# A change to a kernel

A Trainium2 kernel in Tile for eight cores. Each change is traced through the code before it is run; then its result is given, and at the end why.

## The inputs

From the reference program:

~~~python
D_MODEL = 1024
BATCH = 1
SEQ = 512
DEPTH = 2
GRID_W = 64
CTX_LEN = 256
D_MIX = D_MODEL
D_FOURIER = D_MIX // 2
FOURIER_GROUPS = 8
FOURIER_GW = D_FOURIER // FOURIER_GROUPS
D_MLSTM = D_MIX - D_FOURIER
MLSTM_HEADS = 4
MLSTM_HD = D_MLSTM // MLSTM_HEADS
N_GATE = 4 * MLSTM_HEADS
D_IN = D_FOURIER + 2 * D_MLSTM + N_GATE
CONV_K = 3
CHUNK = 128
D_FF = 2816
N_MOD = 9
FFN_RES = 0.5
EPS = 1e-6
kernel_name = "hybrid_fourier_mlstm_macaron_dit"
_drawn_inputs = setup_float32
def setup_float32(seed: int = 0) -> dict:
    key = jax.random.key(0)
    ks = jax.random.split(key, 20)
    nrm = lambda k, shape, s: jax.random.normal(k, shape, jnp.float32) * s
    forget_bias = jnp.linspace(3.0, 6.0, MLSTM_HEADS, dtype=jnp.float32)
    gb = nrm(ks[14], (DEPTH, 4, MLSTM_HEADS), 0.1)
    gb = gb + jnp.stack([jnp.zeros_like(forget_bias), forget_bias,
                         jnp.zeros_like(forget_bias), forget_bias])[None]
    return {
        "x": nrm(ks[0], (BATCH, SEQ, D_MODEL), 1.0),
        "c": nrm(ks[1], (BATCH, D_MODEL), 1.0),
        "ctx": nrm(ks[2], (BATCH, CTX_LEN, D_MODEL), 1.0),
        "c_ctx": nrm(ks[3], (D_MODEL,), 1.0),
        "w_ada": nrm(ks[4], (DEPTH, D_MODEL, N_MOD * D_MODEL), 0.5 * D_MODEL ** -0.5),
        "b_ada": nrm(ks[5], (DEPTH, N_MOD * D_MODEL), 0.02),
        "norm_w": 1.0 + nrm(ks[6], (DEPTH, 6, D_MODEL), 0.05),
        "w_ff_in": nrm(ks[7], (DEPTH, 2, D_MODEL, 2 * D_FF), D_MODEL ** -0.5),
        "w_ff_out": nrm(ks[8], (DEPTH, 2, D_FF, D_MODEL), D_FF ** -0.5),
        "w_in": nrm(ks[9], (DEPTH, D_MODEL, D_IN), D_MODEL ** -0.5),
        "w_fmix": nrm(ks[10], (DEPTH, FOURIER_GROUPS, FOURIER_GW, FOURIER_GW), FOURIER_GW ** -0.5),
        "conv_w": nrm(ks[11], (DEPTH, CONV_K, CONV_K, D_MLSTM), (CONV_K * CONV_K) ** -0.5),
        "conv_b": nrm(ks[12], (DEPTH, D_MLSTM), 0.02),
        "w_qkv": nrm(ks[13], (DEPTH, 3, MLSTM_HEADS, MLSTM_HD, MLSTM_HD), MLSTM_HD ** -0.5),
        "gate_b": gb,
        "mlstm_norm_w": 1.0 + nrm(ks[15], (DEPTH, D_MLSTM), 0.05),
        "w_out": nrm(ks[16], (DEPTH, D_MIX, D_MODEL), D_MIX ** -0.5),
    }
def setup_float32(seed=0):
    import zlib
    import numpy as np
    out = dict(_drawn_inputs(seed))
    spreads = {}
    factors = {'conv_b': 3.072, 'mlstm_norm_w': 4.469}
    for name, (base, spread) in spreads.items():
        noise = np.random.default_rng([zlib.crc32(name.encode()), seed]).standard_normal(out[name].shape)
        drawn = base * np.exp(spread * noise) if base else spread * noise
        out[name] = __import__('jax').numpy.asarray(drawn.astype(out[name].dtype))
    for name, factor in factors.items():
        out[name] = (out[name] * factor).astype(out[name].dtype)
    return out
def setup_inputs():
    return {k: jnp.asarray(v).astype(jnp.bfloat16) for k, v in setup_float32(0).items()}
~~~

## The kernel

This version passes the check below. Parts that the changes do not touch are left out, as marked.

~~~python
import numpy as np
import ml_dtypes
import concourse.bass as bass
from concourse import mybir
BF = mybir.dt.bfloat16
F32 = mybir.dt.float32
I32 = mybir.dt.int32
A = mybir.AluOpType
AF = mybir.ActivationFunctionType
GROUPS = [list(range(8))]
DBG = None
def input_shard_spec():
# ... lines 13 to 22 left out
def _bf(x):
    return np.ascontiguousarray(np.asarray(x, dtype=np.float32)).astype(ml_dtypes.bfloat16)
def _f32(x):
    return np.ascontiguousarray(np.asarray(x, dtype=np.float32))
def _tables():
    t = {}
    ident = np.eye(128)
    t["identb"] = _bf(ident)
    r = np.arange(128)
    t["msum"] = _f32((r[:, None] % 32) == (r[None, :] % 32))
    t["identf"] = _f32(ident)
    after_f = (r[:, None] > r[None, :]).astype(np.float32)
    after_b = (r[:, None] < r[None, :]).astype(np.float32)
    t["gf"] = _f32(np.stack([after_f, after_b, -np.ones((128, 128))], 1))
    for nm, n in (("x", 512), ("c", 256)):
        i = np.arange(n)
        ang = 2 * np.pi * ((i[:, None] * i[None, :]) % n) / n
        sc = 1.0 / np.sqrt(n * 64.0)
        t["cos" + nm] = _bf(np.cos(ang) * sc)
        t["nsin" + nm] = _bf(-np.sin(ang) * sc)
    i = np.arange(64)
    ang = 2 * np.pi * ((i[:, None] * i[None, :]) % 64) / 64
    t["cs64"] = _bf(np.concatenate([np.cos(ang), np.sin(ang)], 1))
    big = 1e30
    mf = np.where(r[:, None] <= r[None, :], 0.0, big)
    mb = np.where(r[:, None] >= r[None, :], 0.0, big)
    t["mask"] = _bf(np.concatenate([mf] * 4 + [mb] * 4, 1))
    rows = [[0, 1, 2, 3], [32, 33, 34, 35], [0, 1, 32, 33]]
    sel = np.zeros((128, 12))
    for b in range(3):
# ... lines 53 to 58 stand in the diff
        for g in range(4):
            ab[pid, 64 + g * 4 + pid // 2, 128 + g] = 1.0
            ab[pid, 96 + g * 4 + pid // 2, 128 + g] = 1.0
    t["abt"] = _bf(ab)
    selj = np.zeros((16, 8, 128))
# ... lines 64 to 69 left out
    t["selj"] = _bf(selj)
    selq = np.zeros((4, 128))
    for q in range(4):
        selq[q, q * 32:(q + 1) * 32] = 1.0
    t["selq"] = _bf(selq)
# ... lines 75 to 79 left out
class _Ev:
    def __init__(self):
        self.t = None
class _Driver:
    def __init__(self):
# ... lines 85 to 93 stand in the diff
        while self.tasks:
            best, soon = None, None
            for t in self.tasks:
                if t[4] is not None:
                    if t[4].t is None:
# ... lines 99 to 101 left out
                if t[2] <= self.now:
                    if best is None or (t[0], t[1]) < (best[0], best[1]):
                        best = t
                elif soon is None or t[2] < soon:
                    soon = t[2]
            if best is None:
                assert soon is not None, "stuck"
                self.now = soon
                continue
            with self.scope(best[5]):
                r = next(best[3], self)
            if r is self:
                self.tasks.remove(best)
                continue
            if r is None:
                continue
            if isinstance(r, _Ev):
                best[4] = r
                continue
            pe, lat = r[0], r[1]
# ... lines 122 to 128 stand in the diff
    with ExitStack() as ctx:
        ET = mybir.EngineType
        ctx.enter_context(tc.manual_schedule(engines={ET.PE, ET.SP, ET.Pool, ET.Activation}))
        _body(tc, nc, ins, outs, ctx)
def _body(tc, nc, ins, outs, ctx):
    one = ctx.enter_context(tc.sbuf_pool(name="one", bufs=1))
# ... lines 135 to 138 left out
    V, S, T, G = nc.vector, nc.scalar, nc.tensor, nc.gpsimd
# ... lines 140 to 142 left out
    D = _Driver()
    D.scope = nc.named_scope
# ... lines 145 to 147 left out
        def matmul(*a, **k):
            last_pe[0] = T.matmul(*a, **k)
        @staticmethod
        def transpose(*a, **k):
            last_pe[0] = T.transpose(*a, **k)
    P = PE
    def dump(name, ap, dtype=BF):
# ... lines 155 to 157 left out
        nc.sync.dma_start(out=d[tuple(slice(None) for _ in ap.shape)], in_=ap)
        DBG.append(name)
    def big():
        return pbig.tile([128, 512], F32, name="big", tag="big")
    def ms():
        return pms.tile([128, 512], F32, name="ms", tag="ms")
# ... lines 164 to 173 left out
    def table(name, shape, src=None, dtype=BF):
        t = nc.inline_tensor(tabs[name], name="tab_" + name)
        tl = one.tile(shape, dtype, name=name)
        ap = t[tuple(slice(None) for _ in tabs[name].shape)]
        load(tl[:], src(ap) if src else ap)
        return tl
    K = {}
    EV = {}
    def ev(*key):
        if key not in EV:
            EV[key] = _Ev()
        return EV[key]
# ... lines 186 to 189 left out
        return one.tile([128, 8, 256], BF, name="piece", tag="piece", bufs=RING)
# ... lines 191 to 202 left out
    def ld_small0():
# ... lines 204 to 206 left out
        K["identb"] = table("identb", [128, 128])
    def ld_x():
        x_own = K["x_own"] = one.tile([96, 1024], BF, name="x_own", tag="yn")
# ... lines 210 to 216 left out
    def ld_norm():
        K["msum"] = table("msum", [128, 128], dtype=F32)
        ld_nwr(0)
        K["selj"] = table("selj", [16, 8, 128])
        K["selq"] = table("selq", [4, 128])
    def ld_w1(l, f, part):
# ... lines 223 to 226 left out
        ks = slice(4 * (part // 2), 4 * (part // 2) + 4)
# ... lines 228 to 239 left out
    def ld_consts(i):
        if i == 0:
            K["cs64"] = table("cs64", [64, 128])
# ... lines 243 to 249 left out
        elif i == 1:
            wv = K["wv"] = one.tile([128, 2, 64], BF, name="wv")
            load(wv[:], ins["w_qkv"][:, 2, 0, :, :].rearrange("l c e -> c l e")[:, :, bass.ds((pid % 2) * 64, 64)])
            wqkv = K["wqkv"] = one.tile([128, 2, 2, 128], BF, name="wqkv")
            for l in range(2):
# ... lines 255 to 260 stand in the diff
            K["mask"] = table("mask", [128, 1024])
            K["sel"] = table("sel", [128, 24])
            hnw = K["hnw"] = one.tile([64, 2, 512], BF, name="hnw")
            for l in range(2):
                load(hnw[:, l, :], ins["mlstm_norm_w"][l, :].partition_broadcast(64))
        else:
            K["cosx"] = table("cosx", [128, 4, 512], lambda a: a.rearrange("(c p) n -> p c n", p=128))
            K["nsinx"] = table("nsinx", [128, 4, 512], lambda a: a.rearrange("(c p) n -> p c n", p=128))
    def ld_mix(l, i):
        src = ins["w_in"][l, :, :].rearrange("(k p) f -> p k f", p=128)
        if i == 0:
            wxm = one.tile([128, 8, 128], BF, name="wxm")
            load(wxm[:], src[:, :, bass.ds((pid // 2) * 128 + 512, 128)])
# ... lines 274 to 280 left out
            MIXW[l] = [wxm, wxfg, ab, [], []]
        elif i < 3:
            w = piece()
            load(w[:], src[:, :, 768 + i * 256:1024 + i * 256])
            MIXW[l][3].append(w)
        else:
# ... lines 287 to 289 left out
            MIXW[l][4].append(w)
    LEFT = {}
    def done(key, n):
        LEFT[key] = LEFT.get(key, n) - 1
        if LEFT[key] == 0:
            D.set(ev("free", key), 0)
    pieces = []
    def next_piece(key):
        pieces.append(key)
        i = len(pieces) - 1 - RING
        return [ev("free", pieces[i])] if i >= 0 else []
    def sev(key, lat=2500.0):
        D.set(ev(*key), lat)
    def loader():
# ... lines 304 to 308 left out
        def run(fn, e, t, waits=(), slow=1.0):
# ... lines 310 to 314 left out
            yield (0, t * 1000 * slow)
        yield from run(ld_small0, ("c",), .1)
        yield from run(lambda: load_ada(0, 0), ("ada", 0, 0), 1.6, next_piece(("ada", 0, 0)))
# ... lines 318 to 323 left out
        sl = 1.8
        def ada_(l, ms):
            for m in ms:
                yield from run(lambda m=m: load_ada(l, m), ("ada", l, m), 1.6, next_piece(("ada", l, m)), sl)
        def wz_(l):
            for i in (1, 2):
                yield from run(lambda i=i: ld_mix(l, i), ("z", l) if i == 2 else None, 1.6, next_piece(("z", l)), sl)
        def wo_(l):
            for i in (3, 4, 5, 6):
                yield from run(lambda i=i: ld_mix(l, i), ("wo", l) if i == 6 else None, 1.6, next_piece(("wo", l)), sl)
        def w12_(l, f, prev):
            for w in prev:
                yield ev("free", ("ffn",) + w)
            for r in w12(l, f):
                yield from run(*r, slow=sl)
        yield from ada_(0, (1, 2, 3, 4))
        yield from run(lambda: ld_consts(0), ("k", 0), .3, (), sl)
        yield from run(lambda: ld_mix(0, 0), ("mix", 0), 2.0, (), sl)
        yield from run(lambda: ld_consts(1), ("k", 1), .8, (), sl)
        yield from run(lambda: ld_consts(2), ("k", 2), 1.0, (), sl)
        yield from wz_(0)
        yield from run(lambda: ld_consts(3), ("k", 3), 2.4, (), sl)
        yield from wo_(0)
        yield from w12_(0, 1, [])
        yield from run(lambda: ld_nwr(1), None, .1, (), sl)
# ... lines 349 to 351 left out
        yield ev("free", ("proj", 0))
        yield from run(lambda: ld_mix(1, 0), ("mix", 1), 2.0, (), sl)
# ... lines 354 to 360 left out
    onesf64 = one.tile([64, 128], F32, name="onesf64")
    G.memset(onesf64[:], 1.0)
# ... lines 363 to 368 left out
    def gather(dst, src, pat, mode="repeat", stream=None):
        with tc.collective(replica_groups=GROUPS, shared_outs=[dst], sems=1, stream=stream) as cc:
            inc = cc.remote_dma_broadcast_einops(dst, src, remote_sem=cc.sems[0], **{mode: pat})
            cc.wait_inc(cc.sems[0], inc, acquire=[dst])
    def newton(v, n, parts):
# ... lines 374 to 376 left out
        V.tensor_scalar(out=y.bitcast(I32), in0=v.bitcast(I32), scalar1=1, scalar2=-1,
                        op0=A.logical_shift_right, op1=A.bitwise_xor)
        V.tensor_scalar_add_int(out=y.bitcast(I32), in0=y.bitcast(I32), scalar=MAGIC)
        for c in (-3.0, -12.0):
            if n == 1:
                V.scalar_tensor_tensor(out=t, in0=y, scalar=y, in1=v, op0=A.mult, op1=A.mult)
            else:
                V.tensor_tensor(out=t, in0=y, in1=y, op=A.mult)
                V.tensor_tensor(out=t, in0=t, in1=v, op=A.mult)
            V.scalar_tensor_tensor(out=y, in0=t, scalar=c, in1=y, op0=A.add, op1=A.mult)
        return y
    def rstd(src):
        junk = two.tile([128, 256], BF, name="junk")
        ssq = thr.tile([128, 1], F32, name="ssq")
        S.activation(junk[:], src, AF.Square, accum_out=ssq[:])
        yield (0, 800)
        p = ms()
        P.matmul(p[:, 0:1], lhsT=K["msum"][:], rhs=ssq[:], start=True, stop=True)
        v = thr.tile([128, 1], F32, name="var")
        V.tensor_scalar(out=v[:], in0=p[:, 0:1], scalar1=1.0 / 1024, scalar2=1e-6, op0=A.mult, op1=A.add)
# ... lines 397 to 399 left out
    def setup():
        yield ev("c")
        sc_rows = one.tile([16, 128], BF, name="sc_rows")
        S.activation(sc_rows[:], K["c_rows"][:], AF.Silu)
        yield (0, 2000)
        p = ms()
        pb = p[:].bitcast(BF)
        P.transpose(out=pb[:, 0:16], in_=sc_rows[:], identity=K["identb"][0:16, 0:16])
        sc = K["sc"] = one.tile([128, 16], BF, name="sc")
        V.tensor_copy(sc[:], pb[:, 0:16])
        D.set(ev("sc"), 300)
    def setup2():
        yield ev("x")
        for s in range(3):
# ... lines 414 to 416 left out
            D.set(ev("res", s), 600)
        yield ev("norm")
        make_nwB(0)
    def setup3():
        yield ev("k", 0)
        cwb = K["cwb"] = one.tile([128, 20], F32, name="cwb")
        p = ms()
        pb = p[:].bitcast(BF)
        P.transpose(out=pb[:, 0:20], in_=K["cw_rows"][:], identity=K["identb"][0:20, 0:20])
        V.tensor_copy(cwb[:], pb[:, 0:20])
        gbB = K["gbB"] = one.tile([128, 8], F32, name="gbB")
        V.tensor_copy(gbB[:], K["gb"][:])
        yield (100, 500)
        for l in range(2):
            diag = K["diag", l] = one.tile([128, 9, 128], BF, name=f"diag{l}")
            for t in range(9):
                V.tensor_scalar(out=diag[:, t, :], in0=K["identb"][:],
                                scalar1=cwb[:, l * 9 + t:l * 9 + t + 1], scalar2=None, op0=A.mult)
                yield (0, 500)
            yield ev("mix", l)
            ab = MIXW[l][2]
            p = ms()
            for j in range(2):
                P.matmul(p[0:64, j * 64:(j + 1) * 64], lhsT=K["cs64"][:, j * 64:(j + 1) * 64],
                         rhs=K["wf"][:, l, :], start=True, stop=True)
            V.tensor_copy(ab[0:64, 0:128], p[0:64, 0:128])
            yield (100, 500)
            D.set(ev("ab", l), 0)
    def make_nwB(l):
        t = one.tile([128, 6, 256], BF, name="nwB")
        nwB[l, 0] = t
        for j in range(0, 6, 2):
            p = ms()
            P.matmul(p[:], lhsT=K["selq"][:], rhs=K["nwr", l][:, j:j + 2, :], start=True, stop=True)
            S.mul(t[:, j, :], p[:, 0:256], 1.0 / 16)
            S.mul(t[:, j + 1, :], p[:, 256:512], 1.0 / 16 if j == 2 else 1.0 / 32)
    def ada(l, ms_list):
        for m in ms_list:
            yield ev("ada", l, m)
# ... lines 456 to 458 left out
        p = big()
        p2 = big() if 4 in ms_list else None
        def dst(i, m):
            return (p[32 * i:32 * i + 2, 0:256] if m < 4 else p2[0:2, 0:128]), 256 if m < 4 else 128
        for i, m in enumerate(ms_list):
            o, w = dst(i, m)
            P.matmul(o, lhsT=onesb[:, 0:2], rhs=bada[l][:, m * 256:m * 256 + w], start=True, stop=False,
                     tile_position=(0, 32 * i if m < 4 else 0))
        for k in range(8):
            for i, m in enumerate(ms_list):
                o, w = dst(i, m)
                P.matmul(o, lhsT=sc[:, k::8], rhs=wada[l, m][:, k, 0:w], start=False, stop=k == 7,
                         tile_position=(0, 32 * i if m < 4 else 0))
        for m in ms_list:
            done(("ada", l, m), 1)
# ... lines 474 to 479 left out
        gather(allm[:, 0:n], mod[:, 0:n], "R s f -> S (R s) f")
# ... lines 481 to 483 left out
        def put(m, ty, srcp, cols):
# ... lines 485 to 488 left out
            if m % 3 == 0:
                S.copy(d, srcp)
            elif m % 3 == 1:
                V.scalar_tensor_tensor(out=d, in0=srcp, scalar=1.0, in1=nwB[l, 0][:, 2 * sub, cols],
                                       op0=A.add, op1=A.mult)
            else:
                V.tensor_tensor(out=d, in0=srcp, in1=nwB[l, 0][:, 2 * sub + 1, cols], op=A.mult)
        selj = K["selj"]
        for i, m in enumerate(ms_list):
            if m < 4:
                for par in range(2):
                    p = ms()
# ... lines 501 to 503 left out
                    for ty in (1, 0):
                        put(2 * m + par, ty, p[:, ty * 256:(ty + 1) * 256], slice(0, 256))
                    D.set(ev("mod", l, 2 * m + par), 1000)
                    yield (270, 300)
            else:
                p = ms()
                for ty in range(2):
# ... lines 511 to 514 left out
                    put(8, ty, p[:, ty * 256:(ty + 1) * 256], slice(0, 256))
                D.set(ev("mod", l, 8), 1000)
# ... lines 517 to 519 left out
    def pre(s, l, sub):
# ... lines 521 to 526 left out
        V.scalar_tensor_tensor(out=t[:], in0=res[s][:], scalar=z, in1=MT[l, sub, ty][:, 1, :],
                               op0=A.mult, op1=A.mult)
        h = two.tile([128, 256], BF, name="h")
        V.tensor_tensor(out=h[:], in0=t[:], in1=MT[l, sub, ty][:, 0, :], op=A.add)
        yield (0, 900)
        p = ms()
# ... lines 533 to 536 left out
        for j in range(2):
            (S.copy if j else V.tensor_copy)(
                hT[:].rearrange("p (q j) t -> p j q t", j=2)[:, j],
                pb[:, j * 128:(j + 1) * 128].rearrange("p (q t) -> p q t", q=4))
        HT = one.tile([128, 8, 256], BF, name=f"HT{s}")
        yield (130, 500)
        gather(HT[:], hT[:].rearrange("p k t -> p (k t)"), "R p f -> S p R f", stream=f"s{s}")
        HTt[s] = HT[:].rearrange("p r (k i a) -> p k i r a", k=8, i=2)
        HOWN[s] = hT
        yield (0, 2500)
    def ffn(s, l, f, prio):
        yield (0, 0, prio)
        yield ev("w1", l, f)
        yield ev("w2", l, f)
        w1, w2, HT = W1[l, f], W2[l, f], HTt[s]
        act = two.tile([128, 3, 256], BF, name="act")
        for hc, (o, n) in enumerate(HID):
            p = big()
            for gu in range(2):
                for k in range(8):
                    P.matmul(p[0:n, gu * 256:(gu + 1) * 256], lhsT=w1[:, k, gu * 352 + o:gu * 352 + o + n],
                             rhs=HT[:, k], start=k == 0, stop=k == 7)
                if gu == 0:
                    if hc == 0 and ev("go").t is None:
                        D.set(ev("go"), 0)
                    yield (1050, 0)
            sg = two.tile([128, 256], BF, name="sg")
            S.activation(sg[0:n], p[0:n, 0:256], AF.Silu)
            V.tensor_tensor(out=act[0:n, hc], in0=sg[0:n], in1=p[0:n, 256:512], op=A.mult)
            yield (1050, 0 if hc < 2 else 700)
        Y = two.tile([128, 2, 1024], BF, name="Y")
        for half in range(2):
            for i in range(2):
                p = big()
# ... lines 571 to 573 left out
                (S.copy if i else V.tensor_copy)(Y[:, i, half * 512:(half + 1) * 512], p[:])
                yield (790, 0)
        done(("ffn", l, f), 2 if (l, f) == (1, 1) else 3)
        yield (0, 1000, prio - 1000)
        Z = one.tile([64, 8, 512], BF, name="Z")
        with tc.collective(replica_groups=GROUPS, shared_outs=[Z[:]], sems=1, stream=f"s{s}") as cc:
            t = 0
            for h in range(2):
                t += cc.remote_dma_broadcast_einops(
                    Z[32 * h:32 * h + 32], Y[:, :, h * 512:(h + 1) * 512], remote_sem=cc.sems[0],
                    rearrange="R (S a) i c -> S (i a) R c")
            cc.wait_inc(cc.sems[0], t, acquire=[Z[:]])
        yield (0, 3300)
        p = ms()
        for r in range(8):
            for q in range(4):
                h = q // 2
                P.matmul(p[32 * q:32 * q + 32, 0:256], lhsT=K["identb"][32 * h:32 * h + 32, 32 * h:32 * h + 32],
                         rhs=Z[32 * h:32 * h + 32, r, (q % 2) * 256:(q % 2 + 1) * 256], start=r == 0, stop=r == 7,
                         tile_position=(32 * h, 32 * q))
        yield (1050, 0)
        return p[:, 0:256]
    def post(s, l, sub, y):
# ... lines 597 to 601 left out
        V.scalar_tensor_tensor(out=u[:], in0=y, scalar=z, in1=MT[l, sub, ty][:, 2, :],
                               op0=A.mult, op1=A.mult)
        V.tensor_tensor(out=res[s][:], in0=res[s][:], in1=u[:], op=A.add)
# ... lines 605 to 610 left out
    def get_seg(l, g):
# ... lines 612 to 616 left out
        if g == "c":
            o.pad = one.tile([128, 258], BF, name="padc")
        else:
            o.pad = one.tile([128, 10, 66], BF, name="padx")
        V.memset(o.pad[:], 0.0)
        o.xmT = one.tile([128, n * 128], BF, name="xmT" + g)
        o.PQ = one.tile([128, n, 128], BF, name="PQ" + g)
        o.IG = one.tile([128, 64], F32, name="IG" + g)
        o.FG = one.tile([128, 64], F32, name="FG" + g)
        o.VE = one.tile([128, n, 65], BF, name="VE" + g)
        V.memset(o.IG[:], 0.0)
# ... lines 628 to 633 left out
    def proj(s, l):
        g = "c" if s == 0 else "x"
        yield ev("ab", l)
        yield ev("k", 1)
        wxm, wxfg, ab, _, _ = MIXW[l]
        o = get_seg(l, g)
        HT = HTt[s]
# ... lines 641 to 659 stand in the diff
            P.matmul(pv[:, i], lhsT=XF[:, i * 128:(i + 1) * 128], rhs=ab[:], start=True, stop=True)
        bs = o.n - 2 - j0
        for gi in range(4):
            t = (o.IG, o.FG)[gi % 2]
            b = K["gbB"][:, l * 4 + gi:l * 4 + gi + 1]
            if gi < 2:
# ... lines 666 to 671 stand in the diff
            c = j0 + i
            P.matmul(p[:, i * 64:(i + 1) * 64], lhsT=o.xmT[:, c * 128:(c + 1) * 128], rhs=K["wv"][:, l, :],
# ... lines 674 to 680 stand in the diff
        n = o.n
        YF = one.tile([128, n, 64], BF, name="YF" + g)
        cs, ns = (K["cosc"], K["nsinc"]) if g == "c" else (K["cosx"], K["nsinx"])
        p = ms()
        for i in range(n):
            m = 0
            for c in range(n):
                for tb, f0 in ((cs, 0), (ns, 64)):
                    P.matmul(p[:, i * 64:(i + 1) * 64], lhsT=tb[:, c, i * 128:(i + 1) * 128],
                             rhs=o.PQ[:, c, f0:f0 + 64], start=m == 0, stop=m == 2 * n - 1)
                    m += 1
        V.tensor_copy(YF[:], p[:, 0:n * 64].rearrange("p (c f) -> p c f", f=64))
        yield (66 * n * n, 400)
        YFg = one.tile([16 * n, 8, 64], BF, name="YFg" + g)
        gather(YFg[:], YF[:], "R (S a) c f -> S (c a) R f", "rearrange", stream="m" + g)
        o.yT = one.tile([128, 8, 16 * n], BF, name="yT" + g)
        yield (0, 2200)
        to_yT(o, YFg[:].rearrange("p r f -> p (r f)"), 0)
        yield (200, 300)
        o.yf_done = True
    def to_yT(o, src, k0):
        w = 16 * o.n
        p = ms()
# ... lines 704 to 708 left out
    def zgate(l, g):
        o = get_seg(l, g)
        yield ev("z", l)
        yield ev("k", 2)
        wz = MIXW[l][3]
        ss = (0,) if g == "c" else (1, 2)
        w = 16 * o.n
        hs = [HOWN[s] for s in ss]
        pz = big()
        for q in range(2):
            for k in range(8):
                for i, s in enumerate(ss):
                    P.matmul(pz[32 * i:32 * i + 32, q * 256:(q + 1) * 256], lhsT=hs[i][:, k, :],
                             rhs=wz[q][:, k, :], start=k == 0, stop=k == 7, tile_position=(0, 32 * i))
            yield (1050, 0)
        done(("z", l), 2 if l == 0 else 1)
        zt = one.tile([64, 512], BF, name="zt")[0:w]
        S.activation(zt, pz[0:w, :], AF.Tanh, scale=0.5)
        o.ZW = one.tile([w, 512], BF, name="ZW" + g)
        V.scalar_tensor_tensor(out=o.ZW[:], in0=zt, scalar=1.0, in1=K["hnw"][0:w, l, :], op0=A.add, op1=A.mult)
    def qkv(l, g, need_q):
# ... lines 730 to 735 left out
        p = big()
        if g == "c":
            for t in range(3):
                P.matmul(p[:, 0:256], lhsT=diag[:, 3 + t, :], rhs=o.pad[:, t:t + 256], start=t == 0, stop=t == 2)
            yield (400, 0)
        else:
            for t in range(9):
                P.matmul(p[:], lhsT=diag[:, t, :], rhs=o.pad[:, t // 3:t // 3 + 8, t % 3:t % 3 + 64],
# ... lines 744 to 747 left out
        S.activation(cvT[:], p[:, 0:w], AF.Silu, bias=cwb[:, 18 + l:19 + l])
        yield (0, 800)
        o.KT = one.tile([128, n, 128], BF, name="KT" + g)
        if need_q:
            o.qT = one.tile([128, w], BF, name="qT" + g)
            kT = one.tile([128, w], BF, name="kT" + g)
            p = big()
            P.matmul(p[:, 0:w], lhsT=wq[:, l, 0, :], rhs=cvT[:], start=True, stop=True)
            V.tensor_copy(o.qT[:], p[:, 0:w])
            p = big()
            P.matmul(p[:, 0:w], lhsT=wq[:, l, 1, :], rhs=cvT[:], start=True, stop=True)
            S.mul(kT[:], p[:, 0:w], ks)
            yield (w, 0)
        p = big()
# ... lines 762 to 764 left out
        S.mul(o.KT[:], p[:, 0:w].rearrange("p (c f) -> p c f", c=n), ks)
        yield (66 * n, 500)
        D.set(ev("KT", l, g), 300)
        if need_q:
            p = big()
            for c in range(n):
                cs = slice(c * 128, (c + 1) * 128)
                P.matmul(p[:, cs], lhsT=kT[:, cs], rhs=o.qT[:, cs], start=True, stop=True)
            o.Sc = one.tile([128, n, 128], BF, name="Sc" + g)
            S.copy(o.Sc[:], p[:, 0:w].rearrange("p (c f) -> p c f", c=n))
            yield (66 * n, 0)
            D.set(ev("S", l, g), 700)
    def gates(l, g, need_q):
# ... lines 778 to 783 stand in the diff
        o.LF, o.PR = LF, PR
        V.scalar_tensor_tensor(out=ef[:], in0=o.FG[:], scalar=-1.0, in1=o.FG[:], op0=A.mult, op1=A.max)
        S.activation(ef[:], ef[:], AF.Exp, scale=-1.0)
        S.activation(ef[:], ef[:], AF.Ln, bias=onesf[:])
        V.scalar_tensor_tensor(out=LF[:], in0=o.FG[:], scalar=0.0, in1=ef[:], op0=A.min, op1=A.subtract)
# ... lines 789 to 808 stand in the diff
        V.tensor_copy(c1[32:64, 0:1], Ml[32:64, 0:1])
        V.transpose(out=c2[:], in_=c1[:])
        if g == "c":
            V.memset(MR[:, 0:1], 0.0)
        else:
            yield ev("minit", l)
# ... lines 815 to 861 stand in the diff
                sb = 2 if g == "c" else b
                p = big()
                m0 = (0, 512, 256)[sb]
                P.matmul(p[:], lhsT=K["identb"][:], rhs=K["mask"][:, m0:m0 + 512], start=True, stop=False)
                P.matmul(p[:], lhsT=AHL[:], rhs=K["sel"][:, 4 * sb:4 * sb + 4].unsqueeze(2).to_broadcast([128, 4, 128]),
                         start=False, stop=False)
                for j in range(4):
                    P.matmul(p[:, j * 128:(j + 1) * 128],
                             lhsT=K["sel"][:, 12 + 4 * sb + j:13 + 4 * sb + j].to_broadcast([128, 128]), rhs=MHL[:],
                             start=False, stop=j == 3)
                S.activation(W[:, 4 * b:4 * b + 4, :], p[:].rearrange("p (b t) -> p b t", b=4), AF.Exp, scale=-1.0)
                yield (800, 0)
            D.set(ev("W", l, g), 800)
        if g == "c":
            p = ms()
            P.matmul(p[0:64, 0:1], lhsT=PR[:], rhs=onesf[:], start=True, stop=True)
            b1, b2 = t64("b1", 64, 32), t64("b2", 64, 32)
            V.memset(b1[:], 0.0)
            V.tensor_copy(b1[:, 0:1], p[0:64, 0:1])
            V.transpose(out=b2[:], in_=b1[:])
# ... lines 882 to 887 stand in the diff
        yield ev("EC", l, g)
        yield ev("KT", l, g)
        EC, VE = o.EC, o.VE
        m = n if g == "c" else n - 1
        VW = one.tile([128, 2, m, 65], BF, name="VW" + g)
        V.tensor_tensor(out=VW[:, 0], in0=VE[:, 0:m, :],
                        in1=EC[:, 1, 0, 0:m].unsqueeze(2).to_broadcast([128, m, 65]), op=A.mult)
        rev = VE[:, n - 1::-1, :] if m == n else VE[:, n - 1:0:-1, :]
        V.tensor_tensor(out=VW[:, 1], in0=rev,
                        in1=EC[:, 1, 1, 0:m].unsqueeze(2).to_broadcast([128, m, 65]), op=A.mult)
        yield (0, 1000)
        p = big()
        pv = p[:, 0:2 * m * 65].rearrange("p (d s f) -> p d s f", d=2, s=m)
        for d in range(2):
            for sl in range(m):
                P.matmul(pv[:, d, sl], lhsT=o.KT[:, order(g, d)[sl], :], rhs=VW[:, d, sl, :], start=True, stop=True)
        CF = o.CF = one.tile([128, 2, m, 65], F32, name="CF" + g)
        if g == "c":
            V.tensor_copy(CF[:, :, 0, :], pv[:, :, 0])
        else:
# ... lines 908 to 918 stand in the diff
        yield (33 * 2 * m, 0)
        D.set(ev("C", l) if g == "c" else ev("Cx", l), 1500)
    def mlstm_out(l, g):
        o = get_seg(l, g)
        n = o.n
        yield ev("S", l, g)
        yield ev("W", l, g)
        VE, W, EC = o.VE, o.W, o.EC
# ... lines 927 to 929 left out
        for d in range(2):
            sc = o.Sc[:] if d == 0 else o.Sc[:, n - 1::-1]
            V.tensor_tensor(out=PB[:, d * n:(d + 1) * n, :], in0=sc, in1=W[:, d * n:(d + 1) * n, :], op=A.mult)
            yield (0, 400)
            pi = big()
            pin = pi[:, 0:n * 65].rearrange("p (s f) -> p s f", s=n)
            for sl in range(n):
                P.matmul(pin[:, sl], lhsT=PB[:, d * n + sl, :], rhs=VE[:, order(g, d)[sl], :], start=True, stop=True)
            pis.append(pin)
# ... lines 939 to 942 left out
        for d in range(2):
            pq = big()
            pqn = pq[:, 0:n * 65].rearrange("p (s f) -> p s f", s=n)
            for sl in range(s0, n):
                cc = order(g, d)[sl]
                if g == "c":
                    cp = o.CB[:, d, sl - 1, :]
                else:
                    cp = c.CB[:, d, 1, :] if sl == 0 else o.CB[:, d, sl - 1, :]
                P.matmul(pqn[:, sl], lhsT=o.qT[:, cc * 128:(cc + 1) * 128], rhs=cp, start=True, stop=True)
            V.tensor_tensor(out=NM[:, d, s0:], in0=pqn[:, s0:],
                            in1=EC[:, 0, d, s0:].unsqueeze(2).to_broadcast([128, n - s0, 65]), op=A.mult)
            V.tensor_tensor(out=NM[:, d, s0:], in0=NM[:, d, s0:], in1=pis[d][:, s0:], op=A.add)
            if s0:
                V.tensor_copy(NM[:, d, 0], pis[d][:, 0])
# ... lines 958 to 964 stand in the diff
                            in1=den[:, d].unsqueeze(2).to_broadcast([128, n, 64]), op=A.mult)
        HS = one.tile([128, n, 64], BF, name="HS" + g)
        V.tensor_tensor(out=HS[:], in0=NM[:, 0, :, 0:64], in1=NM[:, 1, n - 1::-1, 0:64], op=A.add)
        yield (0, 3500)
        w = 16 * n
        Hg = one.tile([w, 8, 64], BF, name="Hg" + g)
        gather(Hg[:], HS[:], "R (S a) c f -> S (c a) R f", "rearrange", stream="m" + g)
# ... lines 972 to 976 left out
            V.bn_stats(out=st[:, h], in_=hg[:, h])
        for h in range(4):
            V.bn_aggr(out=mv[:, h], in_=st[:, h])
        v = one.tile([w, 4], F32, name="hv" + g)
# ... lines 981 to 987 stand in the diff
        ym = one.tile([64, 512], BF, name="ym")[0:w]
        V.tensor_tensor(out=ym, in0=yn.rearrange("p h f -> p (h f)"), in1=o.ZW[:], op=A.mult)
        yield (0, 5000)
        to_yT(o, ym, 4)
# ... lines 992 to 1006 stand in the diff
        yield ev("wo", l)
        yT, wo = SEG[l, g].yT, MIXW[l][4]
        o = 32 if s == 2 else 0
        po = ms()
        for k in range(8):
            for q in range(4):
                P.matmul(po[32 * q:32 * q + 32, 0:256], lhsT=yT[:, k, o:o + 32], rhs=wo[q][:, k, :],
                         start=k == 0, stop=k == 7, tile_position=(0, 32 * q))
# ... lines 1015 to 1017 left out
    def stream(s):
        bulk = 5000 if s else 6000
        chain = bulk - 1000 + s
        yield (0, 0, 30 + s)
        yield ev("res", s)
        yield from pre(s, 0, 0)
        for l in range(2):
            y = yield from ffn(s, l, 0, (4000 + s) if l == 0 else (4900 if s == 0 else bulk + s))
            yield from post(s, l, 0, y)
            yield from pre(s, l, 1)
            yield from proj(s, l)
            if s == 0 and l == 1:
                return
            y = yield from outproj(s, l)
            yield from post(s, l, 1, y)
            yield from pre(s, l, 2)
            y = yield from ffn(s, l, 1, bulk + s)
            yield from post(s, l, 2, y)
            if l == 0:
                yield from pre(s, 1, 0)
        ob = one.tile([32, 1024], BF, name="ob", tag="yn")
        for q in range(4):
            (V.tensor_copy if q % 2 else S.copy)(ob[:, q * 256:(q + 1) * 256], res[s][32 * q:32 * q + 32, :])
        yield (0, 700)
        OG = one.tile([128, 2, 1024], BF, name=f"HT{s}")
        with tc.collective(replica_groups=GROUPS, shared_outs=[OG[:]], sems=1, stream=f"s{s}") as cc:
            t = 0
            for i in range(2):
                t += cc.remote_dma_broadcast_einops(OG[:, i], ob[16 * i:16 * i + 16], remote_sem=cc.sems[0],
                                                    repeat="R a f -> S (R a) f")
            cc.wait_inc(cc.sems[0], t, acquire=[OG[:]])
        nc.sync.dma_start(out=out[0, (s - 1) * 256:s * 256, :].rearrange("(i p) f -> p i f", i=2), in_=OG[:])
    D.add(0, loader())
# ... lines 1051 to 1064 stand in the diff
    D.run()
    K["_est"] = D.now
~~~

## The check

Each version is built for the chip and then run in the instruction-level simulator with its race detector on. The run must end, and the outputs must be finite and agree with the reference within bounds. A version can fail by a data race, a semaphore race, a deadlock, NaN or inf, wrong values, a read of memory that it has not written, or a refusal by the build. The simulator fills memory that was never written with NaN and refuses most reads of bytes that still belong to an earlier tile. Tile gives a tile its slot at its first write; tiles of one tag take their slots in the order in which the code first writes them, while other ready work may be reordered; a deadlock over slots is found when the kernel is built.

## Change 1, to the kernel above

~~~diff
--- before.py
+++ after.py
@@ -53,6 +53,14 @@
         for j in range(4):
             for h in range(2):
                 sel[h * 64 + rows[b][j], b * 4 + j] = 1.0
+    es = np.zeros((128, 4, 128))
+    for d in range(2):
+        for h in range(2):
+            es[64 * h + 32 * d, d] = 1.0
+            es[64 * h + 32 * d, 2 + d] = -1.0
+    t["esel"] = _bf(es)
+    ii = np.concatenate([np.eye(64), np.eye(64)], 0)
+    t["ii"] = _bf(np.stack([ii, -ii], 1))
     t["sel"] = _bf(np.concatenate([-sel, sel], 1))
     ab = np.zeros((8, 112, 132))
     for pid in range(8):
@@ -85,9 +93,9 @@
         self.now = 0.0
         self.tasks = []
         self.n = 0
-    def add(self, prio, gen, name="t"):
+    def add(self, prio, gen, name="t", slow=1.0):
         self.n += 1
-        self.tasks.append([prio, self.n, self.now, gen, None, name])
+        self.tasks.append([prio, self.n, self.now, gen, None, name, slow])
     def set(self, ev, lat=0.0):
         ev.t = self.now + lat
     def run(self):
@@ -122,7 +130,7 @@
             if len(r) > 2:
                 best[0] = r[2]
             self.now += pe
-            best[2] = self.now + lat
+            best[2] = self.now + lat * best[6]
 def kernel(tc, ins, outs):
     nc = tc.nc
     from contextlib import ExitStack
@@ -255,6 +263,8 @@
                 load(wqkv[:, l], ins["w_qkv"][l, 0:2, 0, :, :].rearrange("t c e -> c t e"))
             K["identf"] = table("identf", [128, 128], dtype=F32)
             K["gf"] = table("gf", [128, 3, 128], dtype=F32)
+            K["esel"] = table("esel", [128, 4, 128])
+            K["ii"] = table("ii", [128, 2, 64])
         elif i == 2:
             K["cosc"] = table("cosc", [128, 2, 256], lambda a: a.rearrange("(c p) n -> p c n", p=128))
             K["nsinc"] = table("nsinc", [128, 2, 256], lambda a: a.rearrange("(c p) n -> p c n", p=128))
@@ -641,19 +651,16 @@
         j0 = 0 if s < 2 else 2
         p = big()
         for k in range(8):
-            P.matmul(p[:, 0:256], lhsT=wxm[:, k, :], rhs=HT[:, k], start=k == 0, stop=k == 7)
-        yield (1050, 0)
-        for k in range(8):
             P.matmul(p[0:112, 256:512], lhsT=wxfg[:, k, :], rhs=HT[:, k], start=k == 0, stop=k == 7)
-        V.tensor_copy(o.xmT[:, j0 * 128:(j0 + 2) * 128], p[:, 0:256])
-        if s == 0:
-            S.copy(o.pad[:, 1:257], p[:, 0:256])
-        else:
-            S.copy(o.pad[:, 2 * j0 + 1:2 * j0 + 5, 1:65], p[:, 0:256].rearrange("p (r c) -> p r c", c=64))
         XF = two.tile([112, 256], BF, name="XF")
         S.copy(XF[:], p[0:112, 256:512])
         V.tensor_tensor(out=XF[96:112], in0=p[96:112, 256:512], in1=XF[96:112], op=A.subtract)
-        yield (1050, 1300)
+        yield (1050, 0)
+        p = big()
+        for k in range(8):
+            P.matmul(p[:, 0:256], lhsT=wxm[:, k, :], rhs=HT[:, k], start=k == 0, stop=k == 7)
+        pxm = p
+        yield (1050, 0)
         p = ms()
         pv = p[:, 0:264].rearrange("p (c f) -> p c f", c=2)
         for i in range(2):
@@ -666,6 +673,13 @@
                 V.tensor_scalar(out=t[:, j0:j0 + 2], in0=pv[:, :, 128 + gi], scalar1=b, scalar2=None, op0=A.add)
             else:
                 V.tensor_scalar(out=t[:, 32 + bs:34 + bs], in0=pv[:, 1::-1, 128 + gi], scalar1=b, scalar2=None, op0=A.add)
+        V.tensor_copy(o.xmT[:, j0 * 128:(j0 + 2) * 128], pxm[:, 0:256])
+        D.set(ev("gate", l, s), 700)
+        if s == 0:
+            S.copy(o.pad[:, 1:257], pxm[:, 0:256])
+        else:
+            S.copy(o.pad[:, 2 * j0 + 1:2 * j0 + 5, 1:65], pxm[:, 0:256].rearrange("p (r c) -> p r c", c=64))
+        yield (150, 600)
         S.copy(o.PQ[:, j0:j0 + 2, :], pv[:, :, 0:128])
         p = ms()
         for i in range(2):
@@ -674,7 +688,7 @@
                      start=True, stop=True)
         V.tensor_copy(o.VE[:, j0:j0 + 2, 0:64], p[:, 0:128].rearrange("p (c f) -> p c f", c=2))
         done(("proj", l), 3)
-        D.set(ev("proj", l, s), 1300)
+        D.set(ev("proj", l, s), 900)
         yield (250, 0)
     def fourier(l, g):
         o = get_seg(l, g)
@@ -778,6 +792,8 @@
         o = get_seg(l, g)
         n = o.n
         identf, gf = K["identf"], K["gf"]
+        if (l, g) != (0, "c"):
+            yield ev("gates", l, "c") if g == "x" else ev("gates", 0, "x")
         def t64(name, rows=128, cols=64):
             return one.tile([rows, cols], F32, name=name + (g if name == "minit" else ""))
         ef, LF, PR = t64("ef"), t64("LF"), t64("PR")
@@ -789,20 +805,20 @@
         V.tensor_tensor_scan(out=PR[:], data0=rst[g][:], data1=LF[:], initial=0.0, op0=A.mult, op1=A.add)
         yield (0, 3000)
         pa = ms()
-        for d in range(2):
-            q = pa[32 * d:32 * d + 32, 0:128]
-            cs = slice(32 * d, 32 * d + 32)
-            P.matmul(q, lhsT=o.IG[:, cs], rhs=identf[:], start=True, stop=False)
-            P.matmul(q, lhsT=PR[:, cs], rhs=gf[:, 2, :], start=False, stop=False)
-            P.matmul(q, lhsT=LF[:, cs], rhs=gf[:, d, :], start=False, stop=True)
+        for step in range(3):
+            for d in range(2):
+                cs = slice(32 * d, 32 * d + 32)
+                w, r = ((o.IG, identf[:]), (PR, gf[:, 2, :]), (LF, gf[:, d, :]))[step]
+                P.matmul(pa[32 * d:32 * d + 32, 0:128], lhsT=w[:, cs], rhs=r, start=step == 0, stop=step == 2,
+                         tile_position=(0, 32 * d))
         Ar = t64("Ar", 64, 128)
         V.tensor_copy(Ar[:], pa[0:64, 0:128])
-        yield (1600, 300)
+        yield (900, 400)
         Ml = t64("Ml", 64, 128)
         V.tensor_tensor_scan(out=Ml[0:32, :], data0=Ar[0:32, :], data1=Ar[0:32, :], initial=NEG, op0=A.max, op1=A.max)
         V.tensor_tensor_scan(out=Ml[32:64, 127::-1], data0=Ar[32:64, 127::-1], data1=Ar[32:64, 127::-1],
                              initial=NEG, op0=A.max, op1=A.max)
-        c1, c2, c3, c4 = (t64(f"c{i}", 64, 32) for i in range(1, 5))
+        c1, c2, c3 = (t64(f"c{i}", 64, 32) for i in range(1, 4))
         MR = t64("MR", 64, 33)
         V.memset(c1[:], NEG)
         V.tensor_copy(c1[0:32, 0:1], Ml[0:32, 127:128])
@@ -815,47 +831,43 @@
             V.tensor_copy(MR[:, 0:1], SEG[l, "c"].minit[:])
         V.tensor_tensor_scan(out=MR[:, 1:33], data0=c2[:], data1=c2[:], initial=MR[:, 0:1], op0=A.max, op1=A.max)
         V.transpose(out=c3[:], in_=MR[:, 0:32])
-        V.transpose(out=c4[:], in_=MR[:, 1:33])
-        Mprev, Mend = c3[:, 0:1], c4[:, 0:1]
+        MRH = one.tile([128, 33], BF, name="MRH")
+        AHL = one.tile([128, 128], BF, name="AHL")
+        MHL = one.tile([128, 128], BF, name="MHL")
+        S.copy(MRH[0:64], MR[:])
         M = t64("M", 64, 128)
-        V.tensor_scalar(out=M[:], in0=Ml[:], scalar1=Mprev, scalar2=None, op0=A.max)
-        D1, D2, D4 = t64("D1", 64, 128), t64("D2", 64, 128), t64("D4", 64, 64)
-        dd = t64("dd", 64, 1)
-        V.tensor_scalar(out=D2[:], in0=Ar[:], scalar1=Mend, scalar2=None, op0=A.subtract)
-        V.tensor_tensor(out=dd[:], in0=Mprev, in1=Mend, op=A.subtract)
-        V.tensor_scalar(out=D4[:], in0=identf[0:64, 0:64], scalar1=dd[:], scalar2=None, op0=A.mult)
+        V.tensor_scalar(out=M[:], in0=Ml[:], scalar1=c3[:, 0:1], scalar2=None, op0=A.max)
+        S.copy(MHL[0:64], M[:])
+        V.tensor_tensor(out=MRH[64:128], in0=MR[:], in1=MRH[0:64], op=A.subtract)
+        S.copy(AHL[0:64], Ar[:])
+        V.tensor_tensor(out=MHL[64:128], in0=M[:], in1=MHL[0:64], op=A.subtract)
+        V.tensor_tensor(out=AHL[64:128], in0=Ar[:], in1=AHL[0:64], op=A.subtract)
+        yield (0, 3600)
+        pc = ms()
+        pcv = pc[:, 0:8 * n].rearrange("p (k d s) -> p k d s", k=4, d=2)
+        es = K["esel"]
+        ii = K["ii"][:].rearrange("p k (d s) -> p k d s", d=2)[:, :, :, 0:n]
+        mprev, mend = MRH[:, 0:n], MRH[:, 1:n + 1]
+        P.matmul(pcv[:, 0], lhsT=MHL[:], rhs=ii[:, 1], start=True, stop=False)
+        for d in range(2):
+            P.matmul(pcv[:, 0, d], lhsT=es[:, d], rhs=mprev, start=False, stop=d == 1)
+        P.matmul(pcv[:, 1], lhsT=AHL[:], rhs=ii[:, 0], start=True, stop=False)
+        for d in range(2):
+            P.matmul(pcv[:, 1, d], lhsT=es[:, 2 + d], rhs=mend, start=False, stop=d == 1)
+        for d in range(2):
+            P.matmul(pcv[:, 2, d], lhsT=es[:, d], rhs=mprev, start=True, stop=False)
+            P.matmul(pcv[:, 2, d], lhsT=es[:, 2 + d], rhs=mend, start=False, stop=True)
+        P.matmul(pcv[:, 3], lhsT=AHL[:], rhs=ii[:, 0], start=True, stop=False)
+        P.matmul(pcv[:, 3], lhsT=MHL[:], rhs=ii[:, 1], start=False, stop=True)
+        EC = one.tile([128, 4, 2, n], F32, name="EC" + g)
+        S.activation(EC[:, 0:3], pcv[:, 0:3], AF.Exp)
         if need_q:
-            AHL = one.tile([128, 128], BF, name="AHL")
-            S.copy(AHL[0:64], Ar[:])
-            V.tensor_tensor(out=AHL[64:128], in0=Ar[:], in1=AHL[0:64], op=A.subtract)
-            MHL = one.tile([128, 128], BF, name="MHL")
-            S.copy(MHL[0:64], M[:])
-            V.tensor_tensor(out=MHL[64:128], in0=M[:], in1=MHL[0:64], op=A.subtract)
-            V.tensor_scalar(out=D1[:], in0=M[:], scalar1=-1.0, scalar2=Mprev, op0=A.mult, op1=A.add)
-            negM = t64("negM", 64, 128)
-            V.tensor_scalar(out=negM[:], in0=M[:], scalar1=-1.0, scalar2=None, op0=A.mult)
-        yield (0, 4500)
-        pc = ms()
-        P.matmul(pc[:, 64:128], lhsT=D2[:], rhs=identf[0:64, 0:64], start=True, stop=True)
-        P.matmul(pc[:, 192:256], lhsT=onesf64[:], rhs=D4[:], start=True, stop=True)
-        if need_q:
-            P.matmul(pc[:, 0:64], lhsT=D1[:], rhs=identf[0:64, 0:64], start=True, stop=True)
-            for d in range(2):
-                cs = slice(32 * d, 32 * d + 32)
-                q = pc[:, 128 + 32 * d:160 + 32 * d]
-                P.matmul(q, lhsT=gf[:, 2, :], rhs=PR[:, cs], start=True, stop=False)
-                P.matmul(q, lhsT=gf[:, d, :], rhs=LF[:, cs], start=False, stop=False)
-                P.matmul(q, lhsT=negM[:], rhs=identf[0:64, cs], start=False, stop=True)
-        EC = one.tile([128, 4, 2, n], F32, name="EC" + g)
-        pcv = pc[:, 0:256].rearrange("p (k d s) -> p k d s", k=4, d=2)[:, :, :, 0:n]
-        if need_q:
-            S.activation(EC[:], pcv, AF.Exp)
-        else:
-            S.activation(EC[:, 1], pcv[:, 1], AF.Exp)
-            S.activation(EC[:, 3], pcv[:, 3], AF.Exp)
+            V.tensor_tensor(out=EC[:, 3], in0=pcv[:, 3],
+                            in1=o.IG[:].rearrange("p (d s) -> p d s", d=2)[:, :, 0:n], op=A.subtract)
+            S.activation(EC[:, 3], EC[:, 3], AF.Exp)
         o.EC = EC
         yield (700, 0)
-        D.set(ev("EC", l, g), 500)
+        D.set(ev("EC", l, g), 600)
         if need_q:
             W = o.W = one.tile([128, 2 * n, 128], BF, name="W" + g)
             for b in range(n // 2):
@@ -882,6 +894,7 @@
             o.minit = t64("minit", 64, 1)
             V.tensor_tensor(out=o.minit[:], in0=MR[:, n:n + 1], in1=b2[:, n - 1:n], op=A.add)
             D.set(ev("minit", l), 1000)
+        D.set(ev("gates", l, g), 0)
     def states(l, g):
         o = get_seg(l, g)
         n = o.n
@@ -908,11 +921,11 @@
             yield ev("C", l)
             c = SEG[l, "c"]
             for d in range(2):
-                V.scalar_tensor_tensor(out=CF[:, d, 0, :], in0=c.CF[:, d, 1, :], scalar=EC[:, 3, d, 0:1],
+                V.scalar_tensor_tensor(out=CF[:, d, 0, :], in0=c.CF[:, d, 1, :], scalar=EC[:, 2, d, 0:1],
                                        in1=pv[:, d, 0], op0=A.mult, op1=A.add)
         for sl in range(1, m):
             for d in range(2):
-                V.scalar_tensor_tensor(out=CF[:, d, sl, :], in0=CF[:, d, sl - 1, :], scalar=EC[:, 3, d, sl:sl + 1],
+                V.scalar_tensor_tensor(out=CF[:, d, sl, :], in0=CF[:, d, sl - 1, :], scalar=EC[:, 2, d, sl:sl + 1],
                                        in1=pv[:, d, sl], op0=A.mult, op1=A.add)
         o.CB = one.tile([128, 2, m, 65], BF, name="CB" + g)
         S.copy(o.CB[:], CF[:])
@@ -958,7 +971,7 @@
             yield (40 * n, 0)
         den = one.tile([128, 2, n], F32, name="den" + g)
         V.scalar_tensor_tensor(out=den[:], in0=NM[:, :, :, 64], scalar=-1.0, in1=NM[:, :, :, 64], op0=A.mult, op1=A.max)
-        V.tensor_tensor(out=den[:], in0=den[:], in1=EC[:, 2], op=A.max)
+        V.tensor_tensor(out=den[:], in0=den[:], in1=EC[:, 3], op=A.max)
         V.reciprocal(den[:], den[:])
         for d in range(2):
             V.tensor_tensor(out=NM[:, d, :, 0:64], in0=NM[:, d, :, 0:64],
@@ -981,7 +994,7 @@
         V.tensor_scalar(out=v[:], in0=mv[:, :, 1], scalar1=1e-6, scalar2=None, op0=A.add)
         z = newton(v[:], 4, w)
         V.tensor_scalar(out=z, in0=z, scalar1=1.0 / 32, scalar2=None, op0=A.mult)
-        yn = one.tile([64, 4, 128], F32, name="yn", tag="yn")[0:w]
+        yn = one.tile([64, 4, 128], BF, name="yn", tag="yn")[0:w]
         for h in range(4):
             V.tensor_scalar(out=yn[:, h], in0=hg[:, h], scalar1=mv[:, h, 0:1], scalar2=z[:, h:h + 1],
                             op0=A.subtract, op1=A.mult)
@@ -992,15 +1005,18 @@
         yield (200, 0)
         D.set(ev("yT", l, g), 300)
     def mixer(l, g, need_q, prio):
+        sl = 1.8 if g == "c" else 1.0
+        for s in ((0,) if g == "c" else (1, 2)):
+            yield ev("gate", l, s)
+        D.add(prio, gates(l, g, need_q), f"m{g}{l}", sl)
         for s in ((0,) if g == "c" else (1, 2)):
             yield ev("proj", l, s)
-        D.add(prio, gates(l, g, need_q), f"m{g}{l}")
-        D.add(prio + 1, qkv(l, g, need_q), f"m{g}{l}")
-        D.add(prio + 2, states(l, g), f"m{g}{l}")
+        D.add(prio + 1, qkv(l, g, need_q), f"m{g}{l}", sl)
+        D.add(prio + 2, states(l, g), f"m{g}{l}", sl)
         if need_q:
-            D.add(prio + 3, mlstm_out(l, g), f"m{g}{l}")
-            D.add(prio + 4, fourier(l, g), f"m{g}{l}")
-            D.add(prio + 5, zgate(l, g), f"m{g}{l}")
+            D.add(prio + 3, mlstm_out(l, g), f"m{g}{l}", sl)
+            D.add(prio + 4, fourier(l, g), f"m{g}{l}", sl)
+            D.add(prio + 5, zgate(l, g), f"m{g}{l}", sl)
     def outproj(s, l):
         g = "c" if s == 0 else "x"
         yield ev("yT", l, g)
@@ -1051,14 +1067,14 @@
     D.add(10, setup())
     D.add(20, setup2())
     D.add(11, ada(0, [0]))
-    D.add(30, setup3())
-    D.add(12, ada(0, [1, 2]))
-    D.add(13, ada(0, [3, 4]))
-    D.add(14, ada(1, [0]))
-    D.add(15, ada(1, [1, 2]))
-    D.add(16, ada(1, [3, 4]))
+    D.add(30, setup3(), "k", 2.0)
+    D.add(12, ada(0, [1, 2]), "ada0", 2.0)
+    D.add(13, ada(0, [3, 4]), "ada0", 2.0)
+    D.add(14, ada(1, [0]), "ada1", 2.0)
+    D.add(15, ada(1, [1, 2]), "ada1", 2.0)
+    D.add(16, ada(1, [3, 4]), "ada1", 2.0)
     for s in range(3):
-        D.add(40 + s, stream(s), f"S{s}")
+        D.add(40 + s, stream(s), f"S{s}", 1.2 if s == 0 else 1.0)
     for l in range(2):
         D.add(100, mixer(l, "c", l == 0, 300))
         D.add(100, mixer(l, "x", True, 200))
~~~

### Trace

1. The hunks in order.
- `_tables`: adds `esel` (128,4,128) and `ii` (128,2,64), both bf16.
- `_Driver`: a seventh task field `slow`, which scales modelled latency.
- `ld_consts(1)`: loads the two tables.
- `proj`: the `wxfg` product comes first in one `big` tile, `wxm` in a second (`pxm`). The xmT/pad copies move after the gate writes, a `gate` event is added, and `pv` is read by the PQ copy after a new yield.
- `gates`: chained by `gates` events; `pa` is interleaved by step with `tile_position`; c4, D1, D2, D4, dd and negM go; MRH, AHL and MHL are always made; `pc` is regrouped as 8n columns; EC slot 2 becomes the decay and slot 3 the denominator bound.
- `states`, `mlstm_out`: EC indices move, `yn` becomes bf16.
- `mixer` and the task list: gates are added before the `proj` wait; slow factors are passed.

2. Tables. `es[64h+32d, d]=1` and `es[64h+32d, 2+d]=-1`: as lhsT, `es[:, d]` sums rows 32d and 64+32d into all 128 outputs. `ii` stacks two 64-identities, then its negative. Shapes match the `table` calls. Both loads sit under `("k",1)`, which `proj` awaits before it can set `gate`, so `gates` uses them later. Growth is 1024+256 bytes per partition, against removed D1, D2, negM (512 each), D4 (256) and c4 (128), so space does not rise.

3. Driver. `add` appends seven fields; `best[6]` is index 6, the last. The other indices are unchanged. Latency only changes emission order.

4. `proj`, first trip s=0. The first `big` has columns 256:512 written on partitions 0:112 and read there by `S.copy(XF…)` and the subtract on 96:112. Columns 0:256 are unwritten and not read. The second `big` is written in 0:256 and read in 0:256 through `pxm`. Does `p = ms()` lose it? No: `pxm = p` keeps the handle. For s=2, j0=2: xmT columns 256:512, pad rows 5:9, the old values. `gi` writes IG/FG columns j0:j0+2 and, reversed, 32+bs, with bs=n-2-j0=0. The event `gate` is set after them.

5. Do the longer holds close a slot cycle? PE and Activation orders are manual. `pxm` is held over one `yield (1050, 0)`, as the old `p` was, and the first tile has its readers emitted before any yield, so `proj` still holds one `big` at a yield. `pv` is now held over `yield (150, 600)`. A cycle over `ms` slots needs every `ms` slot held by tiles whose readers cannot run before the waiting write does. Other holders across yields are the results of `ffn` and `outproj`, one per stream; a stream in `proj` holds `pv` instead of such a result, so the count per stream does not rise. `gates` emits the readers of `pa` and `pc` before its next yield. The bufs of `pms` are in left-out lines. No printed line makes a cycle; a remainder of doubt stays.

6. The `pa` interleave. Step 0 has start=True for d=0 on partitions 0:32 and d=1 on 32:64; steps 1 and 2 accumulate. Does the start of d=1 clear d=0's bits? The Trainium skill's PSUM page gives the zero region as bank × written quadrants; these are quadrants 0 and 1, hence independent. Column tile 32d equals the output's start partition. Both tiles use row start 0 with K=128, so no two row tiles share the bank.

7. The split values. MR is [64,33], column 0 from memset or minit and 1:33 from the scan, so `S.copy(MRH[0:64], MR[:])` reads written bytes. Low halves go to 64:128 from inputs that both start at partition 0. AHL and MHL are filled alike on all 128 rows before `pc`. The values are finite: c1 is filled with NEG, and for "c" the scan starts at 0, so rows other than 0 and 32 stay 0; minit for "x" adds b2, zero on those rows.

8. The `pc` algebra, n=4. pcv is [128,4,2,4], columns 0:32; for n=2, 0:16. Slot 0: `MHL`·(−ii) = −M, plus es·MRH[:,0:n] = Mprev, the old D1 = Mprev−M. Row 32d of MR holds the running values, since `c3[:,0]`, its block transpose, was Mprev. Slot 1: Ar−Mend with MRH[:,1:n+1], the old D2. Slot 2: Mprev−Mend, the old dd. Slot 3: Ar−M, then −IG. Since pa = IGᵀ −ΣPR + after·LF, Ar−IG−M is the old −ΣPR+after·LF−M. IG's view "(d s)" has the same 32d+s layout.

9. Do those groups clear one another? They share a bank on all quadrants, but run one after another: slot 0's start writes both d, then two start=False additions onto set bits; slot 1's start clears bits only after slot 0 has its sum. Slot 2 with d=0 finishes before d=1 starts. Data survives a clear, by the same page. Each group closes before the next opens.

10. EC readers. `EC[:,0:3]` is always written; slot 3 only if need_q. `states` reads 1 and 2, `mlstm_out` reads 0 and 3 and runs only under need_q. The (1,"c") case leaves slot 3 unwritten and unread. The new subtract has one PSUM input and one SBUF input, which VectorE allows.

11. Accuracy. A bf16 high plus low half leaves about 2^-17 relative error; for exponents of tens that is some 1e-4. The W block already used AHL and MHL. bf16 `yn` precedes a bf16 product, so it adds about one rounding.

12. Event chain: (0,c) → (0,x) → (1,c) → (1,x), each set at the end of `gates`. (0,c) waits on nothing in the chain, and "x" already waited on minit from "c". (1,c) needs (0,x), which needs no layer-1 work. No ring.

13. Early `gates`: it reads IG, FG and the constants, all emitted before `gate`. VE, PQ and pad are read by tasks added after the `proj` waits. The next `IG` memset, in layer 1, waits for the subtract, emitted long before.

14. Forecast. The riskiest access is slot 0's two-part accumulation in the shared `pc` bank, closed by the sequential groups of step 9. The only open doubt is the longer `pv` hold against an unseen slot count. No fault follows from the printed lines; a pass is expected.

Verdict before the run: it passes the check (chance of passing: 80 in 100).

### Result

The version passed the check.

## Why change 1 passed

A near version deadlocked:

~~~text
concourse.bass_interp.DeadlockException: Deadlock detected!
Tile Ar_4055 (needed by I-4056, InstTensorCopy from kernel.py::813) is waiting for a slot of tag 'Ar' (without tag= or offset=, a tile's tag is its name) of pool 'one' (bufs=1); all of that tag's slots are held by Ar_3788.
If the tiles on a line above must be live at the same time, raise bufs= for their tag or give some of them another tag.
Core 0, ins I-4059, InstTensorScalarPtr from kernel.py::816 deadlocked waiting for instruction I-4056, InstTensorCopy from kernel.py::813 to complete in instruction I-4059
[cut]
~~~

From that version to this one:

~~~diff
--- before.py
+++ after.py
@@ -793,4 +793,6 @@
         n = o.n
         identf, gf = K["identf"], K["gf"]
+        if (l, g) != (0, "c"):
+            yield ev("gates", l, "c") if g == "x" else ev("gates", 0, "x")
         def t64(name, rows=128, cols=64):
             return one.tile([rows, cols], F32, name=name + (g if name == "minit" else ""))
@@ -893,4 +895,5 @@
             V.tensor_tensor(out=o.minit[:], in0=MR[:, n:n + 1], in1=b2[:, n - 1:n], op=A.add)
             D.set(ev("minit", l), 1000)
+        D.set(ev("gates", l, g), 0)
     def states(l, g):
         o = get_seg(l, g)
~~~

The dangerous place is `gates`. Its tiles `Ar`, `Ml`, `c1`, `MR` and others come from pool `one` (bufs=1) under names that do not depend on `g` or `l`, so two live `gates` generators share one slot per tag.

In the changed `mixer`, `gates` is added once the `gate` events are set. A generator can stop mid-way, for example at `yield ev("minit", l)`, after `Ar` is written but before `V.tensor_scalar(out=M[:], in0=Ml[:]...)` and `S.copy(AHL[0:64], Ar[:])`. A second generator that then writes `Ar` needs the slot the first still holds.

The near version lacks only the chain. Its message names this: `Ar_4055` waits for the slot, "all of that tag's slots are held by Ar_3788". The rule, from the message and Tile's slots, is that a slot is freed only after its holder's last uses; with bufs=1, so that no other slot of the tag can come free, if those depend on the waiting write, by data or by standing in a manually ordered queue behind work that needs it, nothing moves. In the printed code only `gates` makes `Ar`, once per run, so the two tiles belong to two `gates` tasks; the message does not say which segment and layer each serves.

`yield ev("gates", l, "c") if g == "x" else ev("gates", 0, "x")` with `D.set(ev("gates", l, g), 0)` lets one generator emit all its instructions before the next starts. The kernel before the change had no chain and passed the check; there `gates` was added only after the `proj` events of its own segment, and that later start likely kept the generators apart (its emission order is not shown).

On a chip. No chip run of this version is shown, and a pass in the simulator leaves that open.

The trace in hindsight. Step 12 decided the safety but treated the chain only as a possible ring; it never says that the `gates` tiles share bufs=1 slots, which is what the chain protects. So the deciding risk was missed, though the order it found, (0,c) → (0,x) → (1,c) → (1,x), is right.

Step 14 is wrong to call slot 0's accumulation the riskiest access: the shared tags were the larger risk, closed only by the chain, and step 5 looked for slot cycles only in the PSUM tags. Step 2's count of the growth leaves out the new `MRH` (66 bytes per partition); its conclusion still holds, 1346 bytes against 1920 removed. Step 5 rested on left-out buffer counts; the pass settles that doubt for the build and simulator. Step 13's left-out `get_seg` lines also bear on its claim about `IG`.

Recounted and sound: `es` rows 32d and 64+32d, `pcv` columns 0:32 at n=4, the slot algebra.

To carry over. When a change starts a generator earlier, list its single-buffer tags that do not carry the segment's name, and check that an event keeps a second instance from writing them before the first has emitted its last readers.
